# Output projection: three residual buffers instead of two, with the residual rows loaded one tile ahead

A Trainium2 kernel in raw Bass, reviewed for correctness before it was run.

## The reference

~~~python
import math
import jax
import jax.numpy as jnp
from jax import lax
import numpy as np
D_MODEL = 2048
BATCH = 1
SEQ = 512
DEPTH = 1
DEC_BATCH = 8
DEC_SEQ = 4
PAST_LEN = 4096
PAGE_SIZE = 128
MIX_A = D_MODEL // 2
MIX_B = D_MODEL - MIX_A
GDN_HEADS = 8
GDN_DK = MIX_A // GDN_HEADS
GDN_DV = MIX_A // GDN_HEADS
QK_W = GDN_HEADS * GDN_DK
QKV_W = 2 * QK_W + GDN_HEADS * GDN_DV
CONV_W = 4
CHUNK = 64
POOL_WINDOWS = (2, 4, 8, 16)
POOL_GROUPS = len(POOL_WINDOWS)
POOL_CH = MIX_B // POOL_GROUPS
POOL_BUF = max(POOL_WINDOWS) - 1
N_MEM = 256
X_HEADS = 4
X_HEAD_DIM = D_MODEL // X_HEADS
EPS = 1e-6
COL_ZA = QKV_W
COL_A = COL_ZA + GDN_HEADS * GDN_DV
COL_B = COL_A + GDN_HEADS
COL_U = COL_B + GDN_HEADS
COL_ZB = COL_U + MIX_B
IN_COLS = COL_ZB + MIX_B
kernel_name = "hymba_gdn_pool_memxattn_step"
def rmsnorm(x, g):
    xf = x.astype(jnp.float32)
    y = xf * lax.rsqrt(jnp.mean(xf * xf, axis=-1, keepdims=True) + EPS) * g.astype(jnp.float32)
    return y.astype(x.dtype)
def l2norm(x):
    xf = x.astype(jnp.float32)
    return xf * lax.rsqrt(jnp.sum(xf * xf, axis=-1, keepdims=True) + EPS)
def short_conv(x, buf, w):
    t_len = x.shape[1]
    ext = jnp.concatenate([buf.astype(x.dtype), x], axis=1)
    y = sum(ext[:, j:j + t_len] * w[j] for j in range(CONV_W))
    return jax.nn.silu(y), ext[:, ext.shape[1] - (CONV_W - 1):]
def gated_delta_rule(q, k, v, g, beta, s0, chunk):
    bsz, t_len, n_h, _ = q.shape
    dv = v.shape[-1]
    n_c = t_len // chunk
    def blocks(a):
        a = a.astype(jnp.float32).reshape((bsz, n_c, chunk, n_h) + a.shape[3:])
        return jnp.moveaxis(a, (1, 3), (0, 2))
    qc, kc, vc, bc = blocks(q), blocks(k), blocks(v), blocks(beta)
    gc = jnp.cumsum(blocks(g), axis=-1)
    kb = kc * bc[..., None]
    vb = vc * bc[..., None]
    idx = jnp.arange(chunk)
    incl = idx[:, None] >= idx[None, :]
    strict = idx[:, None] > idx[None, :]
    diff = gc[..., :, None] - gc[..., None, :]
    decay_incl = jnp.exp(jnp.where(incl, diff, -jnp.inf))
    decay_strict = jnp.where(strict, decay_incl, 0.0)
    low = jnp.einsum('nbhik,nbhjk->nbhij', kb, kc) * decay_strict
    eye = jnp.eye(chunk, dtype=jnp.float32)
    t_inv = lax.linalg.triangular_solve(low + eye, jnp.broadcast_to(eye, low.shape),
                                        left_side=True, lower=True, unit_diagonal=True)
    u = jnp.einsum('nbhij,nbhjv->nbhiv', t_inv, vb)
    w = jnp.einsum('nbhij,nbhjk->nbhik', t_inv, kb * jnp.exp(gc)[..., None])
    a_intra = jnp.einsum('nbhik,nbhjk->nbhij', qc, kc) * decay_incl
    def step(s, xs):
        q_, k_, u_, w_, g_, a_ = xs
        v_new = u_ - jnp.einsum('bhck,bhkv->bhcv', w_, s)
        o = (jnp.einsum('bhck,bhkv->bhcv', q_ * jnp.exp(g_)[..., None], s)
             + jnp.einsum('bhij,bhjv->bhiv', a_, v_new))
        g_last = g_[..., -1]
        k_dec = k_ * jnp.exp(g_last[..., None] - g_)[..., None]
        s = s * jnp.exp(g_last)[..., None, None] + jnp.einsum('bhck,bhcv->bhkv', k_dec, v_new)
        return s, o
    s_fin, o = lax.scan(step, s0.astype(jnp.float32), (qc, kc, u, w, gc, a_intra))
    o = jnp.moveaxis(o, (0, 2), (1, 3)).reshape(bsz, t_len, n_h, dv)
    return o, s_fin
def multiscale_pool(u, buf, pos0, pool_w, pool_scale):
    bsz, t_len, c = u.shape
    ext = jnp.concatenate([buf.astype(u.dtype), u], axis=1)
    cs = jnp.cumsum(ext.astype(jnp.float32), axis=1)
    cs = jnp.concatenate([jnp.zeros((bsz, 1, c), jnp.float32), cs], axis=1)
    pos = pos0 + jnp.arange(t_len)
    outs = []
    for gi, win in enumerate(POOL_WINDOWS):
        sl = slice(gi * POOL_CH, (gi + 1) * POOL_CH)
        hi = cs[:, POOL_BUF + 1:POOL_BUF + 1 + t_len, sl]
        lo = cs[:, POOL_BUF + 1 - win:POOL_BUF + 1 - win + t_len, sl]
        cnt = jnp.minimum(win, pos + 1).astype(jnp.float32)[None, :, None]
        d = (hi - lo) / cnt - u[:, :, sl].astype(jnp.float32)
        outs.append(jnp.einsum('btc,cd->btd', d.astype(u.dtype), pool_w[gi]))
    y = jnp.concatenate(outs, axis=-1) * pool_scale
    return y, ext[:, ext.shape[1] - POOL_BUF:]
def memory_kv(mem, norm_mem, w_ck, w_cv):
    bsz, n_mem, _ = mem.shape
    hm = rmsnorm(mem, norm_mem)
    mk = (hm @ w_ck).reshape(bsz, n_mem, X_HEADS, X_HEAD_DIM)
    mv = (hm @ w_cv).reshape(bsz, n_mem, X_HEADS, X_HEAD_DIM)
    return mk, mv
def hybrid_layer(x, mem_k, mem_v, s0, conv_buf, pool_buf, pos0, chunk,
                 norm_mix, w_in, conv_w, a_log, dt_bias, gdn_norm, pool_w, pool_scale, w_out,
                 norm_cross, w_cq, w_co):
    bsz, t_len, _ = x.shape
    h = rmsnorm(x, norm_mix)
    proj = h @ w_in
    qkv, conv_new = short_conv(proj[..., :QKV_W], conv_buf, conv_w)
    q = l2norm(qkv[..., :QK_W].reshape(bsz, t_len, GDN_HEADS, GDN_DK)) * (GDN_DK ** -0.5)
    k = l2norm(qkv[..., QK_W:2 * QK_W].reshape(bsz, t_len, GDN_HEADS, GDN_DK))
    v = qkv[..., 2 * QK_W:].reshape(bsz, t_len, GDN_HEADS, GDN_DV)
    z_a = proj[..., COL_ZA:COL_A].reshape(bsz, t_len, GDN_HEADS, GDN_DV)
    beta = jax.nn.sigmoid(proj[..., COL_B:COL_U].astype(jnp.float32))
    g = -jnp.exp(a_log.astype(jnp.float32)) * jax.nn.softplus(
        proj[..., COL_A:COL_B].astype(jnp.float32) + dt_bias.astype(jnp.float32))
    o, s_new = gated_delta_rule(q, k, v, g, beta, s0, chunk)
    o_a = (rmsnorm(o.astype(x.dtype), gdn_norm) * jax.nn.silu(z_a)).reshape(bsz, t_len, MIX_A)
    pooled, pool_new = multiscale_pool(proj[..., COL_U:COL_ZB], pool_buf, pos0, pool_w, pool_scale)
    o_b = pooled * jax.nn.silu(proj[..., COL_ZB:])
    x = x + jnp.concatenate([o_a, o_b], axis=-1) @ w_out
    h2 = rmsnorm(x, norm_cross)
    qx = (h2 @ w_cq).reshape(bsz, t_len, X_HEADS, X_HEAD_DIM)
    scores = jnp.einsum('bthd,bmhd->bhtm', qx, mem_k).astype(jnp.float32) * (X_HEAD_DIM ** -0.5)
    probs = jax.nn.softmax(scores, axis=-1).astype(x.dtype)
    ctx = jnp.einsum('bhtm,bmhd->bthd', probs, mem_v).reshape(bsz, t_len, D_MODEL)
    x = x + ctx @ w_co
    return x, s_new, conv_new, pool_new
def setup_inputs(seed: int = 0) -> dict:
    key = jax.random.key(seed)
    ks = jax.random.split(key, 26)
    f32 = jnp.float32
    n_l = DEPTH
    def nrm(k, shape, scale):
        return jax.random.normal(k, shape, f32) * scale
    def gain(k, shape):
        return 1.0 + 0.02 * jax.random.normal(k, shape, f32)
    dt = jnp.exp(jax.random.uniform(ks[11], (n_l, GDN_HEADS), f32, math.log(1e-3), math.log(1e-1)))
    dt_bias = dt + jnp.log(-jnp.expm1(-dt))
    a_log = jnp.log(jax.random.uniform(ks[12], (n_l, GDN_HEADS), f32, 1.0, 16.0))
    return {
        "x_prompt": nrm(ks[0], (BATCH, SEQ, D_MODEL), 1.0),
        "x_sample": nrm(ks[1], (DEC_BATCH, DEC_SEQ, D_MODEL), 1.0),
        "mem_prompt": nrm(ks[2], (BATCH, N_MEM, D_MODEL), 1.0),
        "cache_mem_k": nrm(ks[3], (n_l, DEC_BATCH, N_MEM, X_HEADS, X_HEAD_DIM), 1.0),
        "cache_mem_v": nrm(ks[4], (n_l, DEC_BATCH, N_MEM, X_HEADS, X_HEAD_DIM), 1.0),
        "state_delta": nrm(ks[5], (n_l, DEC_BATCH, GDN_HEADS, GDN_DK, GDN_DV), 0.1),
        "state_conv": nrm(ks[6], (n_l, DEC_BATCH, CONV_W - 1, QKV_W), 1.0),
        "state_pool": nrm(ks[7], (n_l, DEC_BATCH, POOL_BUF, MIX_B), 1.0),
        "norm_mix": gain(ks[8], (n_l, D_MODEL)),
        "w_in": nrm(ks[9], (n_l, D_MODEL, IN_COLS), D_MODEL ** -0.5),
        "conv_w": nrm(ks[10], (n_l, CONV_W, QKV_W), CONV_W ** -0.5),
        "a_log": a_log,
        "dt_bias": dt_bias,
        "gdn_norm": gain(ks[13], (n_l, GDN_DV)),
        "pool_w": nrm(ks[14], (n_l, POOL_GROUPS, POOL_CH, POOL_CH), POOL_CH ** -0.5),
        "pool_scale": gain(ks[15], (n_l, MIX_B)),
        "w_out": nrm(ks[16], (n_l, D_MODEL, D_MODEL), D_MODEL ** -0.5),
        "norm_mem": gain(ks[17], (n_l, D_MODEL)),
        "norm_cross": gain(ks[18], (n_l, D_MODEL)),
        "w_cq": nrm(ks[19], (n_l, D_MODEL, D_MODEL), D_MODEL ** -0.5),
        "w_ck": nrm(ks[20], (n_l, D_MODEL, D_MODEL), D_MODEL ** -0.5),
        "w_cv": nrm(ks[21], (n_l, D_MODEL, D_MODEL), D_MODEL ** -0.5),
        "w_co": nrm(ks[22], (n_l, D_MODEL, D_MODEL), D_MODEL ** -0.5),
        "norm_final": gain(ks[23], (D_MODEL,)),
    }
def reference(x_prompt, x_sample, mem_prompt, cache_mem_k, cache_mem_v, state_delta, state_conv,
              state_pool, norm_mix, w_in, conv_w, a_log, dt_bias, gdn_norm, pool_w, pool_scale,
              w_out, norm_mem, norm_cross, w_cq, w_ck, w_cv, w_co, norm_final):
    xp, xs = x_prompt, x_sample
    bp, tp, _ = xp.shape
    ts = xs.shape[1]
    chunk_p = min(CHUNK, tp)
    mk_l, mv_l, dp_l, cp_l, pp_l, ds_l, cs_l, ps_l = [], [], [], [], [], [], [], []
    for l in range(DEPTH):
        lw = dict(norm_mix=norm_mix[l], w_in=w_in[l], conv_w=conv_w[l], a_log=a_log[l],
                  dt_bias=dt_bias[l], gdn_norm=gdn_norm[l], pool_w=pool_w[l],
                  pool_scale=pool_scale[l], w_out=w_out[l], norm_cross=norm_cross[l],
                  w_cq=w_cq[l], w_co=w_co[l])
        mk_p, mv_p = memory_kv(mem_prompt, norm_mem[l], w_ck[l], w_cv[l])
        xp, d_p, c_p, p_p = hybrid_layer(
            xp, mk_p, mv_p,
            jnp.zeros((bp, GDN_HEADS, GDN_DK, GDN_DV), jnp.float32),
            jnp.zeros((bp, CONV_W - 1, QKV_W), xp.dtype),
            jnp.zeros((bp, POOL_BUF, MIX_B), xp.dtype),
            0, chunk_p, **lw)
        xs, d_s, c_s, p_s = hybrid_layer(
            xs, cache_mem_k[l], cache_mem_v[l], state_delta[l], state_conv[l], state_pool[l],
            PAST_LEN, ts, **lw)
        mk_l.append(mk_p); mv_l.append(mv_p); dp_l.append(d_p); cp_l.append(c_p); pp_l.append(p_p)
        ds_l.append(d_s); cs_l.append(c_s); ps_l.append(p_s)
    y_prompt = rmsnorm(xp, norm_final)
    y_sample = rmsnorm(xs, norm_final)
    return (y_prompt, y_sample, jnp.stack(mk_l), jnp.stack(mv_l), jnp.stack(dp_l), jnp.stack(cp_l),
            jnp.stack(pp_l), jnp.stack(ds_l), jnp.stack(cs_l), jnp.stack(ps_l))
_drawn_inputs = setup_inputs
def setup_inputs(seed=0):
    import zlib
    import numpy as np
    out = dict(_drawn_inputs(seed))
    spreads = {}
    factors = {'gdn_norm': 7.543,
     'pool_scale': 8.0,
     'norm_mem': 2.824,
     'norm_cross': 8.0,
     'norm_final': 2.868}
    for name, (base, spread) in spreads.items():
        noise = np.random.default_rng([zlib.crc32(name.encode()), seed]).standard_normal(out[name].shape)
        drawn = base * np.exp(spread * noise) if base else spread * noise
        out[name] = jnp.asarray(drawn.astype(out[name].dtype))
    for name, factor in factors.items():
        out[name] = (out[name] * factor).astype(out[name].dtype)
    return out
~~~

## The kernel before

This version passed the check below.

Parts that the change does not touch are left out, as marked.

~~~python
from contextlib import ExitStack
from dataclasses import dataclass
import numpy as np
import concourse.bass as bass
from concourse import mybir
F32 = mybir.dt.float32
F32R = mybir.dt.float32r
ALU = mybir.AluOpType
ACT = mybir.ActivationFunctionType
AX_X = mybir.AxisListType.X
P = 128
D = 2048
KT = D // P
SEQ = 512
NB, NT = 8, 4
NS = NB * NT
TOK = SEQ + NS
HALF = TOK // 2
HEADS = 8
MEM = 256
XH, XD = 4, 512
DT = XD // P
MIX = 1024
QKV = 3 * MIX
NQKV = QKV // P
COL_A = 4 * MIX
COL_U = COL_A + 2 * HEADS
COL_ZB = COL_U + MIX
WINDOWS = (2, 4, 8, 16)
NG = 4
BUF = 15
EPS = 1e-6
CH = SEQ // P
LEVELS = 7
# ... lines 35 to 38 left out
OWN_BANK = strip_size(0) + strip_size(2)
CSEG = 3 + NT
EXTN = 3 + SEQ + NB * CSEG
YN = EXTN - 3
USEG = BUF + NT
UN = BUF + SEQ + NB * USEG
NTILE = 116
KW = 4
C_ID, C_EPS, C_LNQ, C_ONE, C_INCL, C_OWN, C_UP = 0, 128, 129, 136, 264, 392, 424
NFIRST = C_ONE
T32 = 32
C_SUB = C_UP + T32
C_BLK, C_E16 = C_SUB + P, C_SUB + 2 * P
C_SINCL = C_E16 + BLK
C_SSUB, C_BM = C_SINCL + 32, C_SINCL + 64
C_SEL = C_BM + NB // 2
C_INV = C_SEL + NS
NCONST = C_INV + NG * 16
C_REQ = NCONST
NCONST_ALL = C_REQ + NB * NS
G_MIX, G_MEM, G_CROSS, G_FINAL, G_GDN, G_POOL = 0, 16, 32, 48, 64, 65
NGAIN = 73
NCONV = 4 * NQKV
# ... lines 62 to 94 left out
def build(nc, t):
    with ExitStack() as ctx:
        ARENA, ARENA_END = 16512, 229344
        def sem(name):
            return ctx.enter_context(nc.semaphore(name))
# ... lines 100 to 111 left out
        M_RAW = 0
        M_HIGH = M_RAW + 4 * D
        M_A = M_HIGH + 2 * D
        M_B = M_A + 2 * KT * TOK
        M_C = M_B + KT * TOK
        M_END = (ARENA_END - ARENA) // 32 * 8
# ... lines 118 to 131 left out
        M_W = keep.pos[0]
        M_HIMIX = M_END - KT * TOK
        M_DELTA = M_W + 3400
        M_ROWS = M_END - 576
# ... lines 136 to 138 left out
        pj = ctx.enter_context(nc.psum_tensor("pj", [P, 4, 512], F32))
        dk = ctx.enter_context(nc.psum_tensor("dk", [P, 4, 512], F32))
        xT_d = nc.dram_tensor("xT_scratch", [KT, P, TOK], F32, kind="Internal").ap()
        x2_d = nc.dram_tensor("x2_scratch", [CH, P, D], F32, kind="Internal").ap()
        x2s_d = nc.dram_tensor("x2s_scratch", [NS, KT, 4, NS], F32, kind="Internal").ap()
        kvT_d = nc.dram_tensor("kvT_scratch", [2 * KT, P, MEM], F32, kind="Internal").ap()
        keysT_d = nc.dram_tensor("keysT_scratch", [NB, P, KT, MEM], F32, kind="Internal").ap()
        row_d = nc.dram_tensor("row_scratch", [2, HEADS, TOK], F32, kind="Internal").ap()
# ... lines 147 to 157 left out
        STAGES = ("mem", "head", "pool", "out", "cq", "co")
        FIRST = {"mem": 0, "head": 8, "pool": 16, "out": 20, "cq": 24, "co": 25}
        COUNT = {"mem": 8, "head": 8, "pool": 4, "out": 4, "cq": 1, "co": 4}
# ... lines 161 to 224 left out
        def tokens(x):
            return lambda k, o, n: x[:, k, o:o + n]
        def product(q, n_tok=TOK):
            return pj[:, 2 * (q % 2):2 * (q % 2) + 2, 0:HALF] if n_tok == TOK else pj[:, 2 * (q % 2), 0:n_tok]
        def halves(x):
            return x.rearrange("p (b n) -> p b n", b=2)
        hm_hi = put("hm_hi", [KT, MEM], F32R, M_B)
# ... lines 232 to 254 left out
        MEM_GROUPS, KEY_GROUPS = 8, 4
# ... lines 256 to 287 left out
        def x_take_high(act, c, slot, part, dst, lo, rows, g0):
            act.wait_ge(x_turned, c + 1)
            for m in range(4):
                k = 4 * part + m
                a = act.activation(dst[:, k, bass.ds(lo, rows)], dk[:, slot % 3, m * rows:(m + 1) * rows], ACT.Copy,
                                   scale=gain[:, g0 + k:g0 + k + 1])
            a.then_inc(x_high, 1)
        def x_take_low(dve, nhigh, slot, part, hi, dst, lo, rows, g0):
            dve.wait_ge(x_high, nhigh + 1)
            for m in range(4):
                k = 4 * part + m
                a = dve.scalar_tensor_tensor(dst[:, k, bass.ds(lo, rows)], dk[:, slot % 3, m * rows:(m + 1) * rows],
                                             gain[:, g0 + k:g0 + k + 1], hi[:, k, bass.ds(lo, rows)].bitcast(F32),
                                             ALU.mult, ALU.subtract)
            a.then_inc(x_bank, 1)
# ... lines 303 to 332 left out
        def sp_mem(sp):
# ... lines 334 to 343 left out
            for j in range(MEM_GROUPS):
                for q in range(4):
# ... lines 346 to 350 left out
                    if q == 2 and 1 <= j <= 5:
# ... lines 352 to 358 left out
                        sp.wait_ge(x_bank, banked_before(j) + 4)
                        sp.dma_start(xT_d[:, :, j * P - P:j * P - P + x_block(j)].rearrange("k p r -> p k r"),
                                     xts[:, :, 0:x_block(j)]).then_inc(xts_stored, 16)
                    if q == 0 and j == 6:
# ... lines 363 to 366 left out
        def store_natural(sp, g):
            dst = (t["mem_k_prompt"] if g < KEY_GROUPS else t["mem_v_prompt"])[0, 0].rearrange("(m p) h d -> p m (h d)", p=P)
            sp.wait_ge(pj_read, 4 * g + 4)
            sp.dma_start(dst[:, :, bass.ds((g % KEY_GROUPS) * 512, 512)], mst[:]).then_inc(mst_stored, 16)
        def store_turned(sp, g):
            sp.wait_ge(kts_ready, 2 * g + 2)
            sp.dma_start(kvT_d[4 * g:4 * g + 4, :, :].rearrange("k p r -> p k r"), kts[:]).then_inc(kts_stored, 16)
        def turn_natural(g, i):
            def step(pe):
                pe.wait_ge(pj_read, 4 * g + 4)
                at_least(pe, kts_ready, 2 * g + i)
                for d in range(2):
# ... lines 379 to 387 left out
        def multiply_mem(pe, j, q, steps):
            w = 4 * j + q
            pe.wait_ge(hi_cast, w + 1)
            if q == 0:
                at_least(pe, pj_read, 4 * j - 4)
            u = 0
            for wt, xs in ((high_wide[q % 2], (hm_hi, hm_lo)), (low_wide[q], (hm_hi,))):
# ... lines 395 to 474 left out
        def take_natural(eng, g, m):
# ... lines 476 to 480 left out
            a = eng.tensor_copy(o, i) if m else eng.activation(o, i, ACT.Copy)
            a.then_inc(pj_read, 2)
        def act_mem(act):
            act.preload_act_table_set("sqrt_and_others")
# ... lines 485 to 597 left out
        SQ = put("sq", [2, TOK], F32, fold_at)
# ... lines 599 to 621 left out
        S_ = slice(0, NS)
# ... lines 623 to 643 left out
        NLEV = LEVELS - L0
        NSUB = 2 * (BLK - 1) + 1
# ... lines 646 to 661 left out
        AB_HIGH, AB_LOW = slice(0, 64), slice(64, P)
# ... lines 663 to 669 left out
        H_ = slice(0, HEADS)
# ... lines 671 to 723 left out
        ACT_ROWS_BEFORE = {0: 0, 1: 2, 2: 7}
        def dve_rows(dve, q):
# ... lines 726 to 729 left out
            if q == 0:
                dve.wait_ge(ab_high, 1)
                dve.tensor_tensor(ab[:, :, AB_LOW], ab_f[:], ab[:, :, AB_HIGH].bitcast(F32), ALU.subtract).then_inc(ab_low, 1)
            if q == "halves":
                dve.wait_ge(ab_done, 1)
                step(dve.tensor_copy(halves(r_w[0:64, :]), dk[AB_LOW, 0:2, 0:HALF]))
                step(dve.tensor_tensor(halves(r_h[0:64, :]), dk[AB_HIGH, 0:2, 0:HALF], halves(r_w[0:64, :]), ALU.add))
            if q == 1:
                x, e, w, l, g, u = (r[H_, :] for r in (r_x, r_e, r_w, r_l, r_g, r_h))
# ... lines 739 to 778 left out
        ROWD_GC = 20
# ... lines 780 to 790 left out
        def pool_ext(pool, h, q):
# ... lines 792 to 796 left out
            at_least(pool, ext_turned, 3 * h + q)
            pool.tensor_copy(ext_sample(ext)[:, :, 0:3], sct[:, q, bass.ds(h, 1), :, :]).then_inc(ext_state, 1)
        def pool_last(pool, h, q):
            pool.wait_ge(pj_read, 4 * (8 + h) + q + 1)
            at_least(pool, ext_turned, 3 * h + q)
            pool.tensor_tensor(ecol[:], ext_sample(ext)[:, :, NT:CSEG], ones[:, 0:3 * NB].rearrange("p (b j) -> p b j", b=NB),
                               ALU.mult).then_inc(ecol_ready, 1)
        def act_take(act, h, q):
            act.wait_ge(tile_done, 4 * (8 + h) + q + 1)
            if q == 3:
                at_least(act, vz_silu, h)
                act.activation(halves(zraw[:]), product(q), ACT.Copy).then_inc(pj_read, 1)
                return
            b = 2 * (q % 2)
# ... lines 811 to 813 left out
            act.activation(ext_sample(ext)[:, :, 3:CSEG],
                           pj[:, b + 1, SEQ - HALF:HALF].rearrange("p (b t) -> p b t", b=NB), ACT.Copy).then_inc(pj_read, 1)
        def pe_ext(h, q):
            def step(pe):
# ... lines 818 to 826 left out
        def sp_st(sp, h, q):
            sp.wait_ge(st_ready, 3 * h + q + 1)
            c = bass.ds((h + 1) * P + (q * MIX - P), P)
            sp.dma_start(t["conv_prompt"][0, 0, :, c], st[0:3, q, 0, :]).then_inc(st_stored, 16)
            sp.dma_start(t["conv_sample"].rearrange("o b j n -> (o b j) n")[:, c], st[0:24, q, 1, :]).then_inc(st_stored, 16)
        def dve_conv(dve, h, q):
            if q == 0:
                at_least(dve, conv_done, 3 * h)
                dve.tensor_copy(hw[:], convw[:, :, :, bass.ds(h, 1)].rearrange("p j g o -> p j (g o)")).then_inc(hw_ready, 1)
                dve.wait_ge(hw_ready, h + 1)
            dve.wait_ge(pj_read, 4 * (8 + h) + q + 1)
            at_least(dve, qk_silu if q < 2 else vz_silu, h)
            y = yq[:, q, 0:YN]
# ... lines 840 to 844 left out
        def act_delta(act, n, q, cast, rows, late_take=lambda: None):
# ... lines 846 to 852 left out
            if q == 0:
# ... lines 854 to 861 left out
                act.activation(sample3(vs), ext_sample(yq[:, 2])[:, :, 0:NT], ACT.Silu)
                act.wait_ge(pj_read, 4 * (8 + n) + 4)
                at_least(act, oa_done, n)
                act.activation(zs[:], zraw[:], ACT.Silu).then_inc(vz_silu, 1)
# ... lines 866 to 915 left out
            if q == 3:
# ... lines 917 to 922 left out
                act.wait_ge(osum_done, n + 1)
                act.activation(halves(rno), dk[:, 0:2, 0:HALF], ACT.Ln, scale=1.0 / P, bias=eps_col).then_inc(oln_done, 1)
                act.wait_ge(oln_done, n + 1)
                act.activation(rno, rno, ACT.Exp, scale=-0.5).then_inc(rno_ready, 1)
                act.preload_act_table(ACT.Silu)
        CONV_C = 3
# ... lines 929 to 940 left out
        def dve_delta(dve, n, q, split, conv):
            if q == 0:
                if is_first(n):
                    dve.tensor_copy(ones_r[:], ones)
                dve.wait_ge(qk_silu, n + 1)
# ... lines 946 to 953 left out
                dve.wait_ge(cols_ready, 1)
                dve.tensor_copy(hc[:, :, 0:4], cols[:, :, 0:4, bass.ds(n, 1)].rearrange("p q b o -> p q (b o)"))
                dve.tensor_copy(hc[S_, :, 4:5], cols[S_, :, 4, bass.ds(n, 1)]).then_inc(hc_ready, 1)
                dve.wait_ge(rn_done, n + 1)
                dve.tensor_tensor(kq[:, 0:2].rearrange("p r n -> p (r n)"), kq[:, 0:2].rearrange("p r n -> p (r n)"), rn,
# ... lines 959 to 1008 left out
            if q == 3:
# ... lines 1010 to 1045 left out
                g = gain[:, G_GDN:G_GDN + 1]
                o = mixo[:, bass.ds(n, 1), :].rearrange("p o n -> p (o n)")
                dve.scalar_tensor_tensor(o[:, 0:SEQ], dk[:, 3, :], g, rno[:, 0:SEQ], ALU.mult, ALU.mult)
                dve.scalar_tensor_tensor(o[:, SEQ:TOK], os_, g, rno[:, SEQ:TOK], ALU.mult, ALU.mult).then_inc(oa_done, 1)
# ... lines 1050 to 1102 left out
        def pe_delta(n):
            chunk = lambda x, c: x[:, c * P:(c + 1) * P]
            def norms(pe):
                if is_first(n):
                    pe.wait_ge(cols_ready, 1)
                    pe.wait_ge(kts_ready, 2 * MEM_GROUPS)
# ... lines 1109 to 1262 left out
        PLACE = [
# ... lines 1264 to 1268 left out
        EXT_AT = {1: 8, 2: 12, 3: 4}
# ... lines 1270 to 1274 left out
        def sp_delta(sp, n, q):
            if q == 0:
# ... lines 1277 to 1279 left out
                for i, o in enumerate((gcb, betab)):
                    sp.dma_start(o[:], row_d[i, bass.ds(n, 1), :].to_broadcast([P, TOK])).then_inc(row_loaded, 16)
                at_least(sp, s0_stored, 16 * n)
                sp.dma_start(s0[:], t["state_delta"][0, :, bass.ds(n, 1), :, :].rearrange("b o k v -> k (b o) v")).then_inc(s0_loaded, 16)
        def sp_delta_out(sp, n):
            sp.wait_ge(s_ready, 4 * n + 4)
            sp.dma_start(t["delta_prompt"][0, 0, bass.ds(n, 1), :, :].rearrange("o k v -> k (o v)"), sst[:, 1, :]).then_inc(s_stored, 16)
            sp.wait_ge(s0_new, n + 1)
            sp.dma_start(t["delta_sample"][0, :, bass.ds(n, 1), :, :].rearrange("b o k v -> k (b o) v"), s0[:]).then_inc(s0_stored, 16)
        def loop_heads(eng, body, peel_last=False):
            body(0)
# ... lines 1291 to 1293 left out
            if peel_last:
                body(HEADS - 1)
        def is_first(h):
            return isinstance(h, int) and h == 0
        def sp_heads(sp):
            def body(h):
                for q in range(4):
                    load_ahead(sp, "head", h, q)
                    if is_first(h):
                        if q == 1:
                            store_natural(sp, MEM_GROUPS - 1)
# ... lines 1305 to 1311 left out
                    if q > 0:
                        sp_st(sp, h, q - 1)
                    if q == 3 and not is_first(h):
                        sp_delta_out(sp, h - 1)
            loop_heads(sp, body, True)
        def act_heads(act):
            def body(h):
                for q in range(4):
                    def cast():
                        cast_high(act, "head", h, q + 1)
                    def rows():
                        if q > 0:
                            act_st(act, h, q - 1)
                    if is_first(h):
                        cast()
                        if q == 0:
# ... lines 1328 to 1335 left out
                    else:
                        act_delta(act, h - 1, q, cast, rows, lambda: act_take(act, h, 1))
                    if q != 3 and (is_first(h) or q != 1):
                        act_take(act, h, q)
            loop_heads(act, body)
# ... lines 1341 to 1343 left out
        def dve_heads(dve):
            def body(h):
                for q in range(4):
                    def split():
                        split_low(dve, "head", h, q + 1)
                    def conv():
                        if q > 0:
                            dve_conv(dve, h, q - 1)
                    if is_first(h):
                        if q == 1:
                            dve_rows(dve, "halves")
                        split()
                        if q == 0:
# ... lines 1357 to 1367 left out
        def pool_heads(pool):
            pool_rows(pool)
            def body(h):
                for q in range(4):
                    def last():
                        if q > 0:
                            pool_last(pool, h, q - 1)
                    if is_first(h):
                        last()
                    if is_first(h) and q == 3:
                        pool.wait_ge(mst_stored, 128)
                        pool.wait_ge(kts_stored, 128)
# ... lines 1380 to 1382 left out
                    def old():
                        if q < 3:
                            pool_ext(pool, h, q)
                    if is_first(h):
                        old()
                    else:
                        pool_delta(pool, h - 1, q, old, last)
            loop_heads(pool, body)
        def pe_heads(pe):
            def body(h):
                steps = delta_steps(h - 1) if not is_first(h) else [
                    {9: [pe_rows]}, {6: [turn_natural(MEM_GROUPS - 1, 0)]}, {6: [turn_natural(MEM_GROUPS - 1, 1)]}, {12: [pe_cols]}]
                for q in range(4):
# ... lines 1396 to 1417 left out
        BLOCKS = MEM // T32
        POOL_UNITS = 9
        OUT_UNITS = 14
# ... lines 1421 to 1439 left out
        SP_QUARTERS, ACT_QUARTERS = (0, 1), (2, 3)
# ... lines 1441 to 1461 left out
        def sp_pool(sp):
            def body(g):
                first = is_first(g)
                for q in range(4):
                    load_ahead(sp, "pool", g, q)
                    if first:
                        sp_delta(sp, HEADS - 1, q)
                    if q == 0:
# ... lines 1470 to 1472 left out
                        at_least(sp, spool_turned, 2 * g)
                        sp.dma_start(spool[0:NB * BUF, :], t["state_pool"].rearrange("o b j n -> (o b j) n")[:, bass.ds(g * 256, 256)]).then_inc(spool_loaded, 16)
                        if not first:
                            if g == 1:
# ... lines 1477 to 1495 left out
        def act_pool(act):
            def body(g):
                first = is_first(g)
                for q in range(4):
                    if not first:
# ... lines 1501 to 1525 left out
                    if q < 2:
                        act.activation(halves(mixo[:, 8 + 2 * g + q, :]), product(q), ACT.Silu).then_inc(pj_read, 1)
                        continue
                    b, i = 2 * (q % 2), q - 2
# ... lines 1530 to 1536 left out
                    act.activation(u_sample(ux)[:, :, 0:BUF],
                                   pj[:, b, HALF:HALF + NB * BUF].rearrange("p (b j) -> p b j", b=NB), ACT.Copy).then_inc(pj_read, 1)
            for g in range(NG):
                body(g)
# ... lines 1541 to 1545 left out
        MIX_PARTS = ((6, 8), (8, 12), (0, 6), (12, 14), (14, 16))
# ... lines 1547 to 1563 left out
        def dve_windows(dve, g, i):
            n = 2 * g + i
            dve.wait_ge(pj_read, 4 * (16 + g) + 2 + i + 1)
            src = ux[:]
            for m in range(g + 1):
# ... lines 1569 to 1586 left out
        def dve_map(dve, g):
            dve.wait_ge(pooled, g + 1)
            for d in range(2):
                o = halves(mixo[:, 8 + 2 * g + d, :])
                dve.scalar_tensor_tensor(o, dk[:, 2 * d:2 * d + 2, 0:HALF], gain[:, G_POOL + 2 * g + d:G_POOL + 2 * g + d + 1],
                                         o, ALU.mult, ALU.mult).then_inc(ob_done, 1)
# ... lines 1593 to 1626 left out
        def pool_ucol(pool, g, i):
            pool.wait_ge(pj_read, 4 * (16 + g) + 2 + i + 1)
            at_least(pool, ux_turned, 2 * g + i)
            pool.tensor_copy(ucol[:].rearrange("p (b t) -> p b t", b=NB), u_sample(ux[:])[:, :, BUF:USEG]).then_inc(ucol_ready, 1)
        def pe_ux(g, i):
            def step(pe):
                pe.wait_ge(ucol_ready, 2 * g + i + 1)
                pe.transpose(pj[0:BUF, 2 * i, 0:P], ux[:, SEQ:SEQ + BUF], ident)
                pe.transpose(pj[0:NS, 2 * i, P:2 * P], ucol[:], ident).then_inc(ux_turned, 1)
            return step
        def pe_map(g):
            def step(pe):
                pe.wait_ge(d_tile, 2 * g + 2)
                pe.wait_ge(pw_loaded, 32 * g + 32)
                at_least(pe, ob_done, 2 * g)
                pe.wait_ge(oa_done, HEADS)
                for d in range(2):
                    for b in range(2):
                        for k in range(2):
                            mm = pe.matmul(dk[:, 2 * d + b, 0:HALF], pw[:, k, d, :], dpool[:, k, b * HALF:(b + 1) * HALF],
                                           start=(k == 0), stop=(k == 1))
                mm.then_inc(pooled, 1)
            return step
        def pe_pool(pe):
            def body(g):
                first = is_first(g)
                steps = delta_steps(HEADS - 1) if first else [{}, {}, {}, {}]
                if not first:
                    steps[0][11] = [pe_ux(g - 1, 1)]
                    steps[1][4] = [pe_map(g - 1)]
                steps[3].setdefault(4, []).append(pe_ux(g, 0))
                for q in range(4):
                    w = 4 * (16 + g) + q
                    if first and q == 0:
                        pe.wait_ge(st_ready, 24)
                    if not first:
                        pe.wait_ge(ust_ready, (2 * g - 1, 2 * g, 2 * g, 2 * g)[q])
                    if q >= 2:
                        pe.wait_ge(spool_loaded, 16 * g + 16)
                        pe.wait_ge(pj_read, w - 1)
                        pe.transpose(pj[:, 2 * (q % 2), HALF:HALF + NB * BUF], spool[0:NB * BUF, (q - 2) * P:(q - 1) * P],
                                     ident[0:NB * BUF, 0:NB * BUF]).then_inc(spool_turned, 1)
                    multiply(pe, "pool", g, q, tokens(a_hi), tokens(a_lo), TOK, steps[q])
            body(0)
            with pe.Fori(1, NG) as g:
                body(g)
        take = area(M_W, M_HIMIX)
        xr = [take(f"xr{i}", [TOK]) for i in range(2)]
        x2 = [take(f"x2_{i}", [TOK]) for i in range(2)]
        sqx = take("sqx", [TOK])
        acc = take("acc", [TOK])
        xr_loaded = [sem(f"xr_loaded{i}") for i in range(2)]
        x2_stored = [sem(f"x2_stored{i}") for i in range(2)]
        (h_high, h_low, sqx_ready, acc_zero, acc_done) = (sem(n) for n in (
            "h_high", "h_low", "sqx_ready", "acc_zero", "acc_done"))
        x2_turned, xs_turned, x2s_stored = (sem(n) for n in ("x2_turned", "xs_turned", "x2s_stored"))
        xs_t = [put(f"xs_t{i}", [4, NS], F32, M_W - 272 + i * 4 * NS) for i in range(2)]
        assert take.pos[0] + 1536 <= M_HIMIX
        kin_late = put("kin_late", [BLOCKS, P], F32, take.pos[0])
        kout_late = [put("kout_late0", [2, BLOCKS, T32], F32, take.pos[0] + BLOCKS * P),
                     put("kout_late1", [2, BLOCKS, T32], F32, M_C + C_INCL)]
        assert C_INCL + 2 * MEM <= C_INV
        def load_late_units(sp, i, quarters):
            if 1 < i <= OUT_UNITS + 1:
                sp.wait_ge(k_late_turned.sem, k_late_turned.at(2 * (i - 1)))
                b, h = divmod(2 * POOL_UNITS + i - 2, XH)
                for f in range(2):
                    keys_out(sp, kout_late[f], b, 4 * h, 1, 2 * f, 2, k_late_stored[f], quarters)
            if 0 < i <= OUT_UNITS:
                if i == 1:
                    sp.wait_ge(k_turned.sem, k_turned.at(2 * POOL_UNITS))
                b, h = divmod(2 * POOL_UNITS + i - 1, XH)
                keys_in(sp, kin_late, b, h * XD, k_late_loaded, quarters)
        def dve_keys_late(dve, i):
            if 1 < i <= OUT_UNITS + 1:
                dve.wait_ge(k_late_loaded.sem, k_late_loaded.at(64 * (i - 1)))
                for f in range(2):
                    at_least(dve, k_late_stored[f], 64 * (i - 2))
                    keys_turn(dve, kout_late[f], kin_late[:, :, f * 2 * T32:(f + 1) * 2 * T32]).then_inc(k_late_turned.sem, 1)
        def sp_residual(sp, j, q):
            if 4 * j + q >= 2:
                sp.wait_ge(x2_stored[q % 2], 64 * (2 * j + q // 2))
            sp.dma_start(xr[q % 2][:], xT_d[bass.ds(4 * j + q, 1), :, :].rearrange("k p n -> p (k n)")).then_inc(xr_loaded[q % 2], 16)
        def sp_out(sp):
            def body(j):
                for q in range(4):
                    load_ahead(sp, "out", j, q)
                    if is_first(j) and q == 0:
                        sp_ust(sp, NG - 1, 1)
                        sp.wait_ge(d_tile, 8)
                        sp.wait_ge(ux_turned, 8)
                    sp_residual(sp, j, q)
                    if q or not is_first(j):
                        sp_x2(sp, 4 * j + q - 1)
                    load_late_units(sp, 4 * j + q, SP_QUARTERS)
            body(0)
            body(1)
            body(2)
            body(3)
        def sp_x2(sp, i):
            sp.wait_ge(x2_turned, i + 1)
            rows = x2_d[:, :, i * P:(i + 1) * P].rearrange("n (q t) (a f) -> a t (n q) f", t=T32, f=T32)
            for a in range(4):
                sp.dma_start(rows[a], xr[i % 2][a * T32:(a + 1) * T32, 0:SEQ].rearrange("t (b f) -> t b f", f=T32)).then_inc(
                    x2_stored[i % 2], 16)
            if i % 4 == 3:
                sp.wait_ge(xs_turned, i + 1)
                for a in range(4):
                    sp.dma_start(x2s_d[:, i - 3:i + 1, a, :], xs_t[i // 4 % 2][a * NS:(a + 1) * NS]).then_inc(x2s_stored, 16)
        def act_out(act):
            def body(j):
                for q in range(4):
                    cast_high(act, "out", j, q + 1)
                    if is_first(j) and q == 0:
                        act_ust(act, NG - 1, 1)
                        mix_take_high(act, 4)
                    i = 4 * j + q
                    if i:
                        load_late_units(act, i - 1, ACT_QUARTERS)
                    act.wait_ge(pj_read, 80 + i + 1)
                    act.activation(a_hi[:, bass.ds(i, 1), :].rearrange("p o n -> p (o n)"), x2[q % 2][:], ACT.Copy,
                                   scale=gain[:, bass.ds(G_CROSS + i, 1)]).then_inc(h_high, 1)
                    at_least(act, acc_done, i)
                    act.activation(sqx[:], x2[q % 2][:], ACT.Square).then_inc(sqx_ready, 1)
            for j in range(4):
                body(j)
            load_late_units(act, 4 * 4 - 1, ACT_QUARTERS)
        def dve_out(dve):
            def body(j):
                for q in range(4):
                    if is_first(j) and q == 0:
                        dve_windows(dve, NG - 1, 1)
                    split_low(dve, "out", j, q + 1)
                    if is_first(j) and q == 0:
                        dve_map(dve, NG - 1)
                        mix_take_low(dve, 4)
                    i = 4 * j + q
                    dve_keys_late(dve, i)
                    dve.wait_ge(tile_done, 80 + i + 1)
                    dve.wait_ge(xr_loaded[q % 2], 32 * j + 16 * (q // 2) + 16)
                    at_least(dve, x2_turned, i - 1)
                    at_least(dve, sqx_ready, i - 1)
                    at_least(dve, h_low, i - 1)
                    dve.tensor_tensor(halves(x2[q % 2][:]), product(q), halves(xr[q % 2][:]), ALU.add).then_inc(pj_read, 1)
                    dve.wait_ge(h_high, i + 1)
                    dve.scalar_tensor_tensor(a_lo[:, bass.ds(i, 1), :].rearrange("p o n -> p (o n)"), x2[q % 2][:],
                                             gain[:, bass.ds(G_CROSS + i, 1)],
                                             a_hi[:, bass.ds(i, 1), :].rearrange("p o n -> p (o n)").bitcast(F32),
                                             ALU.mult, ALU.subtract).then_inc(h_low, 1)
                    if q == 0:
                        at_least(dve, x2s_stored, 64 * (j - 1))
                    dve.transpose(xs_t[j % 2][:, q, :], x2[q % 2][:, SEQ:TOK]).then_inc(xs_turned, 1)
                    dve.wait_ge(pj_read, 80 + i + 1)
                    dve.transpose(xr[q % 2][:, 0:SEQ], x2[q % 2][:, 0:SEQ]).then_inc(x2_turned, 1)
            for j in range(4):
                body(j)
        def pool_sum(pool):
            pool.wait_ge(pooled, NG)
            pool.memset(acc[:], 0.0).then_inc(acc_zero, 1)
            pool.wait_ge(acc_zero, 1)
            def body(i):
                pool.wait_ge(sqx_ready, i + 1)
                at_least(pool, acc_done, i)
                pool.tensor_tensor(acc[:], acc[:], sqx[:], ALU.add).then_inc(acc_done, 1)
            body(0)
            with pool.Fori(1, 16) as i:
                body(i)
        def pe_out(pe):
            def split(m):
                return lambda pe: pe.wait_ge(mix_low, m)
            pe.wait_ge(ust_ready, 7)
            pe.wait_ge(mix_low, 4)
            for q in range(4):
                steps = {}
                if q == 0:
                    steps = {2: [pe_ux(NG - 1, 1)], 7: [pe_map(NG - 1)], 13: [split(5)]}
                if q == 1:
                    pe.wait_ge(ust_ready, 8)
                multiply(pe, "out", 0, q, tokens(mix_hi), tokens(mix_lo), TOK, steps)
            for j in range(1, 4):
                for q in range(4):
                    multiply(pe, "out", j, q, tokens(mix_hi), tokens(mix_lo))
        qx = put("qx", [KT, TOK], F32, M_B)
        col2 = put("col2", [16], F32, M_END - 64)
        rsb = put("rsb", [NS], F32, M_END - 48)
        own = put("own", [NB, NS], F32, M_END - 64 - NB * NS)
        own_loaded = Reused(vec_loaded, 16 * 8)
        KH = KT // 4
        PAIRS, GROUPS = 6, 12
        GROUP = 7 * KH * P
        q_parts = [put(f"q_part{i}", [7, KH, P], F32, M_RAW + i * GROUP) for i in range(2)]
        part_low = [put(f"q_low{i}", [7, KH, P], F32R, M_RAW + i * GROUP) for i in range(2)]
        part_high = put("q_high", [10, KH, P], F32R, M_RAW + 2 * GROUP)
        M_T = M_W - 272
        q_t = [put(f"q_t{i}", [3, 2, KH, HALF], F32R, M_T + i * 6 * KH * HALF) for i in range(2)]
        assert M_T + 12 * KH * HALF <= M_END - 64 - 2 * NB * NS
        q_both = put("q_both", [2, TOK], F32, M_B + 4 * TOK)
        q_tt = [put(f"q_tt{i}", [3, HALF], F32, M_B + 6 * TOK + i * 3 * HALF) for i in range(2)]
        q_t1 = put("q_t1", [2 * KH, HALF], F32, M_B + 12 * TOK)
        T_ORDER = (4, 5, 6, 7, 0, 1, 2, 3)
# ... lines 1827 to 1850 left out
        CQ = Pairs(w_cq, qx, 96, GROUPS, part_done, part_split, part_cast, part_step, part_loaded, t_step, t_high, t_low,
# ... lines 1852 to 1892 left out
        def t_make(dve, S, idx):
# ... lines 1894 to 1898 left out
            if idx == 4:
                dve.wait_ge(sums_done, 1)
                for k in range(2):
                    dve.wait_ge(x2_stored[k], 512)
                dve.wait_ge(x2s_stored, 256)
            if idx >= 2:
# ... lines 1905 to 1969 left out
        def seven(pe, S, G, o):
            n, p, kh = 7 * G + o, G // 2, G % 2
            pe.wait_ge(S.part_split.sem, S.part_split.at(n + 1))
            if G == 0:
                if o < 4:
                    pe.wait_ge(pj_read, S.base + (3 if o < 2 else 4))
                if o == 4:
                    pe.wait_ge(col2_root, 1)
# ... lines 1978 to 1997 left out
        def sp_cq(sp):
# ... lines 1999 to 2005 left out
            for i in range(2):
                sp.wait_ge(x2_stored[i], 512)
            sp.wait_ge(sums_done, 1)
            sp.wait_ge(kts_stored, 128)
# ... lines 2010 to 2017 left out
        def act_cq(act):
            for q in range(4):
# ... lines 2020 to 2030 left out
                act.wait_ge(tile_done, 96 + q + 1)
                act.activation(halves(qx[:, q, :]), product(q), ACT.Copy).then_inc(pj_read, 1)
            t1_cast(act, CQ, 0)
            for o in range(4, 7):
# ... lines 2035 to 2043 left out
        def dve_cq(dve):
# ... lines 2045 to 2067 left out
            for G in range(GROUPS):
                if G + 1 < GROUPS:
                    part_sums(dve, CQ, G + 1)
                for o in range(7):
                    if G + 1 < GROUPS:
                        part_to_low(dve, CQ, G + 1, o)
                    if G % 2 and o > 0:
                        combine(dve, CQ, G, o)
            dve.wait_ge(pj_read, 100)
            dve.wait_ge(col2_ready, 1)
        def token_sums(pe):
# ... lines 2079 to 2106 left out
        M_PT, M_VT = M_A, M_A + 4 * D
# ... lines 2108 to 2111 left out
        vt_hi = [put(f"vt_hi{h}", [DT, MEM], F32R, M_VT + h * D + DT * MEM) for h in range(XH)]
        qm = [put(f"qm{g}", [2, DT, NS], F32, M_A + 8 * D + 2 * g * DT * NS) for g in range(4)]
        vw_hi = [[put(f"vw_hi{i}_{h}", [2, 512], F32R, at + h * D) for h in range(XH)] for i, at in enumerate((M_VW, M_VT))]
        vw_lo = [[put(f"vw_lo{i}_{h}", [2, 512], F32R, at + h * D + 1024) for h in range(XH)] for i, at in enumerate((M_VW, M_VT))]
        raw_co = [put(f"w_raw_co{i}", [KW, 512], F32, M_RAW + (i + 2) % 4 * D) for i in range(4)]
        low_co = [put(f"w_low_co{i}", [KW, 512], F32R, M_RAW + (i + 2) % 4 * D) for i in range(4)]
        PLACES = {"s0": M_S0, "s1": M_S1, "vw_a": M_VW, "vw_b": M_VW + 4096}
# ... lines 2119 to 2164 left out
        TILE = 4 * FIRST["co"]
        TILES = 4 * XH
        AGAIN = 3 * XH
# ... lines 2168 to 2389 left out
        gain_loaded, xs_loaded = Reused(old_rows, 16), Reused(mst_stored, 128)
        x_half_loaded = [Reused(x2_stored[i], 512) for i in range(2)]
        (out_done, row_added, row_squared, row_summed, row_root, row_over, row_gained, row_scaled_a, row_scaled_v, s_added) = (
            Reused(s, HEADS) for s in (ssq_done, db_ready, t0_done, t_ready, own_ready, rep_done, t_next, tt_done, sup_done, os_done))
        y_stored = sem("y_stored")
        TILE_UNITS = {u: w for w, u in enumerate((0, 1, 2, 3, 8, 9, 10, 11, 16, 17, 18, 19, 20, 21, 22, 23))}
        ROW_UNITS = {u: nc_ for u, nc_ in enumerate(((0, 0), (1, 0), (2, 0), (3, 0)), 4)}
        ROW_UNITS.update({u: nc_ for u, nc_ in enumerate(((0, 1), (1, 1), (2, 1), (3, 1)), 12)})
        ROW_UNITS.update({24 + 2 * n + i: (n, 2 + i) for n in range(CH) for i in range(2)})
        ROW_ORDER = {nc_: i for i, nc_ in enumerate(ROW_UNITS[u] for u in sorted(ROW_UNITS))}
        UNITS = 32
# ... lines 2401 to 2583 left out
        SAMPLE_CHUNKS = {24: 3, 25: 0, 27: 1, 29: 2}
        SQUARES = ([(n, 0) for n in range(CH)] + [(n, 1) for n in range(CH)] +
                   [(4, 3), (0, 2), (4, 0), (0, 3), (1, 2), (4, 1), (1, 3), (2, 2), (4, 2), (2, 3), (3, 2), (3, 3)])
        SQUARED = {x: i + 1 for i, x in enumerate(SQUARES)}
        TURN = {0: 0, 1: 1, 4: 2, 2: 3, 3: 4}
        GAINED = {0: 5, 1: 10, 4: 14, 2: 16, 3: 19}
# ... lines 2590 to 2675 left out
        def sp_rows_out(sp):
# ... lines 2677 to 2697 left out
            for s, v in ((mst_stored, 128), (kts_stored, 128), (xts_stored, 80), (st_stored, 768), (s_stored, 128),
                         (s0_stored, 128), (ust_stored, 16 * 72), (old_rows, 16), (x2_stored[0], 512), (x2_stored[1], 512),
                         (x2s_stored, 256)):
                sp.wait_ge(s, v)
# ... lines 2702 to 2745 left out
INPUTS = ("x_prompt", "x_sample", "mem_prompt", "cache_mem_k", "cache_mem_v", "state_delta", "state_conv", "state_pool",
          "norm_mix", "w_in", "conv_w", "a_log", "dt_bias", "gdn_norm", "pool_w", "pool_scale", "w_out", "norm_mem",
          "norm_cross", "w_cq", "w_ck", "w_cv", "w_co", "norm_final")
OUTPUTS = (("y_prompt", (1, SEQ, D)), ("y_sample", (NB, NT, D)),
# ... lines 2750 to 2752 left out
def kernel(**inputs):
# ... lines 2754 to 2760 left out
    for name in INPUTS + ("consts",):
        a = arrays[f"in_{name}_dram"]
        t[name] = nc.dram_tensor(f"in_{name}_dram", a.shape, mybir.dt.from_np(a.dtype), kind="ExternalInput").ap()
    for i, (name, shape) in enumerate(OUTPUTS):
        t[name] = nc.dram_tensor(f"out_{i}_dram", shape, F32, kind="ExternalOutput").ap()
# ... lines 2766 to 2769 left out
~~~

## The change

In the output-projection stage, each 128-feature tile adds a residual row block that is read back from `xT_d`. The same buffer then holds the transposed sum until it is stored to `x2_d`. The change adds a third buffer in the last row of `a_lo`, which stays free until that row is written, and rotates the buffers by `i % 3`. The load for tile i+1 is then issued before the store of tile i-1, so the vector engine no longer has to wait for a store followed by a load.

~~~diff
--- before.py
+++ after.py
@@ -1670,9 +1670,9 @@
             body(0)
             with pe.Fori(1, NG) as g:
                 body(g)
         take = area(M_W, M_HIMIX)
-        xr = [take(f"xr{i}", [TOK]) for i in range(2)]
+        xr = [take(f"xr{i}", [TOK]) for i in range(2)] + [put("xr2", [TOK], F32, M_A + (2 * KT - 1) * TOK)]
         x2 = [take(f"x2_{i}", [TOK]) for i in range(2)]
         sqx = take("sqx", [TOK])
         acc = take("acc", [TOK])
         xr_loaded = [sem(f"xr_loaded{i}") for i in range(2)]
@@ -1702,21 +1702,24 @@
                 dve.wait_ge(k_late_loaded.sem, k_late_loaded.at(64 * (i - 1)))
                 for f in range(2):
                     at_least(dve, k_late_stored[f], 64 * (i - 2))
                     keys_turn(dve, kout_late[f], kin_late[:, :, f * 2 * T32:(f + 1) * 2 * T32]).then_inc(k_late_turned.sem, 1)
-        def sp_residual(sp, j, q):
-            if 4 * j + q >= 2:
-                sp.wait_ge(x2_stored[q % 2], 64 * (2 * j + q // 2))
-            sp.dma_start(xr[q % 2][:], xT_d[bass.ds(4 * j + q, 1), :, :].rearrange("k p n -> p (k n)")).then_inc(xr_loaded[q % 2], 16)
+        def sp_residual(sp, i):
+            if i >= 3:
+                sp.wait_ge(x2_stored[(i - 3) % 2], 64 * ((i - 3) // 2 + 1))
+            sp.dma_start(xr[i % 3][:], xT_d[i:i + 1, :, :].rearrange("k p n -> p (k n)")).then_inc(xr_loaded[i % 2], 16)
         def sp_out(sp):
             def body(j):
                 for q in range(4):
                     load_ahead(sp, "out", j, q)
                     if is_first(j) and q == 0:
                         sp_ust(sp, NG - 1, 1)
                         sp.wait_ge(d_tile, 8)
                         sp.wait_ge(ux_turned, 8)
-                    sp_residual(sp, j, q)
+                    if is_first(j) and q == 0:
+                        sp_residual(sp, 0)
+                    if 4 * j + q + 1 < KT:
+                        sp_residual(sp, 4 * j + q + 1)
                     if q or not is_first(j):
                         sp_x2(sp, 4 * j + q - 1)
                     load_late_units(sp, 4 * j + q, SP_QUARTERS)
             body(0)
@@ -1726,9 +1729,9 @@
         def sp_x2(sp, i):
             sp.wait_ge(x2_turned, i + 1)
             rows = x2_d[:, :, i * P:(i + 1) * P].rearrange("n (q t) (a f) -> a t (n q) f", t=T32, f=T32)
             for a in range(4):
-                sp.dma_start(rows[a], xr[i % 2][a * T32:(a + 1) * T32, 0:SEQ].rearrange("t (b f) -> t b f", f=T32)).then_inc(
+                sp.dma_start(rows[a], xr[i % 3][a * T32:(a + 1) * T32, 0:SEQ].rearrange("t (b f) -> t b f", f=T32)).then_inc(
                     x2_stored[i % 2], 16)
             if i % 4 == 3:
                 sp.wait_ge(xs_turned, i + 1)
                 for a in range(4):
@@ -1766,19 +1769,21 @@
                     dve.wait_ge(xr_loaded[q % 2], 32 * j + 16 * (q // 2) + 16)
                     at_least(dve, x2_turned, i - 1)
                     at_least(dve, sqx_ready, i - 1)
                     at_least(dve, h_low, i - 1)
-                    dve.tensor_tensor(halves(x2[q % 2][:]), product(q), halves(xr[q % 2][:]), ALU.add).then_inc(pj_read, 1)
+                    dve.tensor_tensor(halves(x2[q % 2][:]), product(q), halves(xr[i % 3][:]), ALU.add).then_inc(pj_read, 1)
                     dve.wait_ge(h_high, i + 1)
+                    if i == KT - 1:
+                        dve.wait_ge(x2_stored[0], 512)
                     dve.scalar_tensor_tensor(a_lo[:, bass.ds(i, 1), :].rearrange("p o n -> p (o n)"), x2[q % 2][:],
                                              gain[:, bass.ds(G_CROSS + i, 1)],
                                              a_hi[:, bass.ds(i, 1), :].rearrange("p o n -> p (o n)").bitcast(F32),
                                              ALU.mult, ALU.subtract).then_inc(h_low, 1)
                     if q == 0:
                         at_least(dve, x2s_stored, 64 * (j - 1))
                     dve.transpose(xs_t[j % 2][:, q, :], x2[q % 2][:, SEQ:TOK]).then_inc(xs_turned, 1)
                     dve.wait_ge(pj_read, 80 + i + 1)
-                    dve.transpose(xr[q % 2][:, 0:SEQ], x2[q % 2][:, 0:SEQ]).then_inc(x2_turned, 1)
+                    dve.transpose(xr[i % 3][:, 0:SEQ], x2[q % 2][:, 0:SEQ]).then_inc(x2_turned, 1)
             for j in range(4):
                 body(j)
         def pool_sum(pool):
             pool.wait_ge(pooled, NG)
~~~

## The check

The check is the build for the chip, then a run in the instruction-level simulator with its race detector on. The run must end, and the outputs must be finite and agree with the reference within bounds. The ways it can end:

A. it passes
B. a data race: two accesses to the same memory (SBUF, PSUM or DRAM) that nothing orders, a PSUM bank conflict among them
C. a semaphore race: a wait that different increments can meet, or an increment or clear that is not ordered with a wait and can change what the wait sees
D. deadlock or hang: instructions wait on each other for ever, whether the build finds the cycle, the simulator stops, or the run times out
E. NaN or inf turns up in an output or on the way
F. wrong values: finite, but they differ from the reference by more than the check allows
G. a read of memory that was never written or still holds another tile's data, or an access out of bounds
H. the build refuses the kernel: no space, an operand or instruction that the hardware rules do not allow, or a check of the builder such as low-precision accumulation
I. the chip stops the program with an error

## The review, before the run

**Placement of `xr2`.** `M_A + (2 * KT - 1) * TOK` is the last of the 2·KT rows between `M_A` and `M_B`. With `a_hi` first, that is row 15 of `a_lo`.
- The earlier readers are the pool-stage matmuls. The first load into `xr2` is load 2, issued at SP trip 1, after `sp.wait_ge(d_tile, 8)`.
- The eighth `d_tile` comes from `dve_windows(3, 1)`, which waits for `pj_read` 80. That count follows the last pool tile, so the old reads are finished.

**Overwriting `xr2`.** `a_lo` row 15 is written only at i = 15. `xr2` serves i = 2, 5, 8, 11 and 14.
- Store 14 brings `x2_stored[0]` to 8·64 = 512, which is the value in `dve.wait_ge(x2_stored[0], 512)`. Safe.
- SP issues store 14 at trip 15, after `x2_turned` 15 from DVE trip 14. Nothing visible there needs the end of DVE trip 15, so there is no cycle. DVE has already run `split_low` for the next tile.

**Buffer rotation.** Load i waits for `x2_stored[(i - 3) % 2] >= 64 * ((i - 3) // 2 + 1)`.
- i=3 needs store 0 (64), i=4 store 1 (64), i=5 store 2 (128), i=15 store 12 (448). All are correct.
- Each awaited store was issued in the preceding SP trip, so SP cannot wait on work that it issues later.
- Store i follows `x2_turned`. DVE increments that after waiting for its own add through `pj_read`, so the load cannot overtake the add's read.
- DVE's add, its transpose and `sp_x2` all use `i % 3`.

**Stores sharing `x2_stored`.** Store i is awaited at SP trip i+2 (load i+3). Store i+2 is issued at trip i+3. By these waits, two stores of one parity do not overlap up to store 14.

**Loads sharing `xr_loaded`: the least trustworthy place.** There are three buffers but only two semaphores.
- Load i+2 now waits only for store i-1. That does not prove DVE has waited for load i.
- Loads 0 and 2 have no store wait between them at all.
- The counts are right: `32 * j + 16 * (q // 2) + 16` equals 16 times the number of loads of that parity. In principle, though, a later load can supply increments to the wait for an earlier one.
- The Trainium skill's page on DMA bandwidth and descriptors warns about exactly this, because completion over the 16 engines is not FIFO.
- The passing version already has a form that looks alike. `x2s_stored` takes four DMAs per group, and DVE waits for 64·(j-1) while SP may already have issued the next group, with no SP wait on `x2s_stored` between groups. Both are SP-queue transfers.
- The checker accepted that pattern, so it most likely orders DMAs of one queue. The new loads are also all on SP. This remains a real hardware weakness.

**Earlier load into `xr1`.** Load 1 moves from SP trip 1 to trip 0, losing the waits of `load_ahead(sp, "out", 0, 1)`.
- If `xr1` overlapped `dpool` or `pw`, it could race with `pe_map(3)`, which runs inside output tile 0.
- The explicit waits on `d_tile` and `ux_turned` suggest `ux` and window scratch lie there. The separate `pooled` wait guards `acc`, further up. The layout is not shown, so some risk remains.

**End of stage.** Store 15 now leaves from `xr0`. The visible later waits require both `x2_stored` semaphores at 512, so the changed buffer-to-parity mapping does no harm. `take.pos[0]` is unchanged because `xr2` uses `put`, so `kin_late` and `kout_late` do not move.

**Build, shapes and numerics.** All trip indices here are Python integers, so `xr[i % 3]` and `xT_d[i:i + 1]` are legal. Shapes, dtypes and arithmetic are unchanged. Each add follows a full residual load, and `a_lo` row 15 is rewritten as F32R before the cross-query stage.

Chances: A 67%, B 10%, C 15%, D 3%, E 0.5%, F 2%, G 1%, H 1%, I 0.5%.

Forecast: A

## The result

The version failed with a semaphore race.

~~~text
SemaphoreRace: SP (I-801) increments semaphore 229:xr_loaded0 from 16 to 32 and is not ordered after DVE (I-4462)'s wait for it >= 16, which can be met by SP (I-797) (incremented it to 16) and also by this update: on hardware the wait may pass after either.
~~~

## The repair

A later version passed the same check. Against the failing version:

~~~diff
--- before.py
+++ after.py
@@ -1669,19 +1669,19 @@
                     multiply(pe, "pool", g, q, tokens(a_hi), tokens(a_lo), TOK, steps[q])
             body(0)
             with pe.Fori(1, NG) as g:
                 body(g)
         take = area(M_W, M_HIMIX)
         xr = [take(f"xr{i}", [TOK]) for i in range(2)] + [put("xr2", [TOK], F32, M_A + (2 * KT - 1) * TOK)]
         x2 = [take(f"x2_{i}", [TOK]) for i in range(2)]
         sqx = take("sqx", [TOK])
         acc = take("acc", [TOK])
-        xr_loaded = [sem(f"xr_loaded{i}") for i in range(2)]
+        xr_loaded = [sem(f"xr_loaded{i}") for i in range(3)]
         x2_stored = [sem(f"x2_stored{i}") for i in range(2)]
         (h_high, h_low, sqx_ready, acc_zero, acc_done) = (sem(n) for n in (
             "h_high", "h_low", "sqx_ready", "acc_zero", "acc_done"))
         x2_turned, xs_turned, x2s_stored = (sem(n) for n in ("x2_turned", "xs_turned", "x2s_stored"))
         xs_t = [put(f"xs_t{i}", [4, NS], F32, M_W - 272 + i * 4 * NS) for i in range(2)]
         assert take.pos[0] + 1536 <= M_HIMIX
         kin_late = put("kin_late", [BLOCKS, P], F32, take.pos[0])
         kout_late = [put("kout_late0", [2, BLOCKS, T32], F32, take.pos[0] + BLOCKS * P),
                      put("kout_late1", [2, BLOCKS, T32], F32, M_C + C_INCL)]
@@ -1700,19 +1700,19 @@
         def dve_keys_late(dve, i):
             if 1 < i <= OUT_UNITS + 1:
                 dve.wait_ge(k_late_loaded.sem, k_late_loaded.at(64 * (i - 1)))
                 for f in range(2):
                     at_least(dve, k_late_stored[f], 64 * (i - 2))
                     keys_turn(dve, kout_late[f], kin_late[:, :, f * 2 * T32:(f + 1) * 2 * T32]).then_inc(k_late_turned.sem, 1)
         def sp_residual(sp, i):
             if i >= 3:
                 sp.wait_ge(x2_stored[(i - 3) % 2], 64 * ((i - 3) // 2 + 1))
-            sp.dma_start(xr[i % 3][:], xT_d[i:i + 1, :, :].rearrange("k p n -> p (k n)")).then_inc(xr_loaded[i % 2], 16)
+            sp.dma_start(xr[i % 3][:], xT_d[i:i + 1, :, :].rearrange("k p n -> p (k n)")).then_inc(xr_loaded[i % 3], 16)
         def sp_out(sp):
             def body(j):
                 for q in range(4):
                     load_ahead(sp, "out", j, q)
                     if is_first(j) and q == 0:
                         sp_ust(sp, NG - 1, 1)
                         sp.wait_ge(d_tile, 8)
                         sp.wait_ge(ux_turned, 8)
                     if is_first(j) and q == 0:
@@ -1760,19 +1760,19 @@
                     if is_first(j) and q == 0:
                         dve_windows(dve, NG - 1, 1)
                     split_low(dve, "out", j, q + 1)
                     if is_first(j) and q == 0:
                         dve_map(dve, NG - 1)
                         mix_take_low(dve, 4)
                     i = 4 * j + q
                     dve_keys_late(dve, i)
                     dve.wait_ge(tile_done, 80 + i + 1)
-                    dve.wait_ge(xr_loaded[q % 2], 32 * j + 16 * (q // 2) + 16)
+                    dve.wait_ge(xr_loaded[i % 3], 16 * (i // 3) + 16)
                     at_least(dve, x2_turned, i - 1)
                     at_least(dve, sqx_ready, i - 1)
                     at_least(dve, h_low, i - 1)
                     dve.tensor_tensor(halves(x2[q % 2][:]), product(q), halves(xr[i % 3][:]), ALU.add).then_inc(pj_read, 1)
                     dve.wait_ge(h_high, i + 1)
                     if i == KT - 1:
                         dve.wait_ge(x2_stored[0], 512)
                     dve.scalar_tensor_tensor(a_lo[:, bass.ds(i, 1), :].rearrange("p o n -> p (o n)"), x2[q % 2][:],
                                              gain[:, bass.ds(G_CROSS + i, 1)],
~~~

## Which parts matter

Each of these was run through the same check:

- only the part of the repair at lines 1678 to 1678 (from `xr_loaded = [sem(f"xr_loaded{i}") for i in range(2)]`) of the failing version: failed with a semaphore race, as before
- only the part of the repair at lines 1709 to 1709 (from `sp.dma_start(xr[i % 3][:], xT_d[i:i + 1, :, :].rearrange("k p n -> p (`) of the failing version: was refused by the build ("IndexError: list index out of range /   line 2713, in _: sp_out(sp) /   line 1725, in sp_out: body(0)")
- only the part of the repair at lines 1769 to 1769 (from `dve.wait_ge(xr_loaded[q % 2], 32 * j + 16 * (q // 2) + 16)`) of the failing version: was refused by the build ("IndexError: list index out of range /   line 2727, in build: @block.vector /   line 2732, in _: dve_out(dve)")
- the repair without its part at lines 1678 to 1678 (from `xr_loaded = [sem(f"xr_loaded{i}") for i in range(2)]`) of the failing version: was refused by the build ("IndexError: list index out of range /   line 2713, in _: sp_out(sp) /   line 1725, in sp_out: body(0)")
- the repair without its part at lines 1709 to 1709 (from `sp.dma_start(xr[i % 3][:], xT_d[i:i + 1, :, :].rearrange("k p n -> p (`) of the failing version: failed with a semaphore race, as before
- the repair without its part at lines 1769 to 1769 (from `dve.wait_ge(xr_loaded[q % 2], 32 * j + 16 * (q // 2) + 16)`) of the failing version: deadlocked ("DeadlockException: Deadlock detected! / simulate(): machine quiescent with 7 timeline(s) still parked — deadlock: /   core 0 I-10590: parked on SemWait { wait: SyncWait { sync_type: semaphore, id: 105, ant_name: Some("lo_split"), wait_mode: sem_ge_imm, wait_value: Some(89), wait_reg: None }, receive_overhead_ns: 12 }")

## Why

The third buffer was added without a third semaphore. `sp_residual` fills `xr[i % 3]` but still increments `xr_loaded[i % 2]`. The vector engine still waits with `dve.wait_ge(xr_loaded[q % 2], 32 * j + 16 * (q // 2) + 16)`.

**Counting the message out.** In the lines shown, only `sp_residual` increments `xr_loaded0`, by 16 per load, and only even loads do so.
- SP trip 0 issues loads 0 and 1, and SP trip 1 issues load 2. The step to 16 is therefore load 0 and the step from 16 to 32 is load 2.
- The wait for 16 belongs to the vector engine's trip 0: 32·0 + 16·0 + 16.
- `if i >= 3:` skips the store wait for load 2. `sp_x2(0)`, where SP waits for `x2_turned` 1, comes after load 2 in SP's trip 1.
- So nothing shows SP that the vector engine has passed its wait for load 0. Either load's increments can help to meet it, as the message says.

**Before the change.** Load 2 first waited for `x2_stored[0]` at 64, which is store 0. Store 0 waits for `x2_turned` 1, and the vector engine raises that after its trip-0 wait. Each increment of a semaphore was thus ordered behind the wait for the previous one.

**Later trips.** For i ≥ 1, load i+2 waits for store i-1, which proves of the vector engine only that it finished trip i-1. Its wait for load i stands in trip i. By the visible lines load i+2 is not ordered after that wait; whether a race recurs in steady state is not shown. Only the first pair is in the message.

**The repair.** Three places change together: three semaphores, the load increments `xr_loaded[i % 3]`, and the wait asks for `16 * (i // 3) + 16`.
- The next increment of load i's semaphore now comes from load i+3. That load waits for store i, hence for `x2_turned` i+1, hence for the vector engine's wait in trip i.
- The totals fit. Semaphore 0 gets loads 0, 3, 6, 9, 12 and 15, which makes 96, and trip 15 asks for 16·5 + 16 = 96.
- This is a cure: at most one load is in flight per semaphore, and no added wait holds the early load back.

**What the partial runs show.**
- The semaphore list alone leaves the third one unused, and the race stays.
- A changed load or wait without the longer list is an `IndexError`, because index 2 does not exist.
- Without the changed load, loads 0 and 2 still share `xr_loaded0`, and the race is the same.
- Without the changed wait, the run deadlocks. `xr_loaded0` is then raised by loads 0, 3, 6 and 9, while the vector engine's trip 6 (j = 1, q = 2) asks for 32 + 16 + 16 = 64, which needs load 9. That wait precedes trip 6's transpose, which raises `x2_turned` to 7. SP's `sp_x2(6)` in SP trip 7 waits for that 7, and load 9 comes only in SP trip 8. The vector engine waits for SP's load 9 while SP waits for the vector engine's transpose. This count rests on the visible lines. The printed message names a wait on `lo_split`, whose lines are left out.

The placement of `xr2`, the reuse wait in `sp_residual`, the `x2_stored[0]` wait at 512 and the earlier load of `xr1` stay unchanged in the passing version. The check accepts all four. The reuse wait is right for the buffers; it no longer orders loads 0 and 2, which share one of only two semaphores.

**Not settled.** `x2s_stored` looks alike, since by the visible lines a later group's increments can come before the vector engine's wait for an earlier one, yet it passes. The lines shown do not say why.

## On a chip

Yes, it could do harm: the Trainium skill's page on DMA bandwidth and descriptors says that a DMA's engines finish independently, and reports stale partitions on trn2 when two DMAs in flight shared one semaphore. Early increments of load 2 could complete the count of 16 before load 0 has fully landed, and the add would read old bytes of `xr[0]`. No chip run of this kernel is shown, so how often that would happen is open.

## The review in hindsight

The review found the exact place. It called the shared `xr_loaded` the least trustworthy one, said "There are three buffers but only two semaphores", and noted "Loads 0 and 2 have no store wait between them at all". Those two loads are the pair in the message. It then chose A with C at 15%.

The step that went wrong is "The checker accepted that pattern, so it most likely orders DMAs of one queue." It argued from the silence about `x2s_stored` to a rule of the checker that nothing shown supports. The page it had just cited says the opposite about completion on one queue. The message refutes the rule, because both increments come from SP.

A direct test was at hand: does a line make the second increment of `xr_loaded0` follow the vector engine's wait for 16? `if i >= 3:` exempts load 2, and `sp_x2(0)` comes after it. The old code had that order through `x2_stored[0]` at 64. Its loss was the evidence to weigh.

The checks of `xr2`, of the rotation and of the end of the stage were sound, and the passing version keeps those lines.

## What to carry to other kernels

When a ring of buffers grows so that DMAs may run further ahead, count the DMAs that can be in flight on each completion semaphore, and give each slot its own. For every wait, find the next increment of that semaphore and the line that orders it after the wait, or after the landing of what the wait counts; issue on the same queue is not such a line. Change the semaphore count, the increments and the wait values together: here each partial change failed by a race, an index error or a deadlock. Do not excuse a race because a similar pattern elsewhere passed, unless the reason why it passed is known.
